# A change to a kernel

A Trainium2 kernel in Tile. Each change is traced through the code before it is run; then its result is given, and at the end why.

## The inputs

From the reference program:

~~~python
D_MODEL = 1024
BATCH = 1
SEQ = 256
DEPTH = 1
SSD_INNER = D_MODEL
SSD_HEAD_DIM = 64
SSD_HEADS = SSD_INNER // SSD_HEAD_DIM
SSD_GROUPS = 4
SSD_STATE = 128
SSD_CHUNK = 128
SSD_CONV = 4
SSD_BC = SSD_GROUPS * SSD_STATE
SSD_CONV_CH = SSD_INNER + 2 * SSD_BC
DT_MIN = 0.001
DT_MAX = 0.1
ATT_HEAD_DIM = 64
ATT_HEADS = D_MODEL // 128
ATT_INNER = ATT_HEADS * ATT_HEAD_DIM
Q_BLOCK = 128
N_GROUPS = 4
EXPERTS_PER_GROUP = 4
N_EXPERTS = N_GROUPS * EXPERTS_PER_GROUP
TOP_K = 2
EXPERT_FF = D_MODEL // 2
IN_SIZES = (SSD_INNER, SSD_CONV_CH, SSD_HEADS, ATT_INNER, ATT_INNER, ATT_INNER, ATT_HEADS, D_MODEL, D_MODEL)
N_IN = sum(IN_SIZES)
N_MOD = 6
DEEPNORM_ALPHA = (2 * DEPTH) ** 0.25
DEEPNORM_BETA = (8 * DEPTH) ** -0.25
LN_EPS = 1e-5
MLA_HEADS = 8
MLA_Q_RANK = 384
MLA_KV_RANK = 256
MLA_NOPE_DIM = 128
MLA_ROPE_DIM = 64
MLA_V_DIM = D_MODEL // MLA_HEADS
ROPE_THETA = 10000.0
DIL_GROUPS = ((128, 1), (512, 4), (2048, 16))
DIL_HEADS = 8
REL_BUCKETS = 32
def setup_inputs(seed=0):
    out = dict(first_inputs(seed))
    for name, value in second_inputs(seed + 1).items():
        if name != "x":
            out[name + "_2"] = value
    return out
def setup_inputs(seed=0):
    import zlib
    import numpy as np
    out = dict(_drawn_inputs(seed))
    spreads = {}
    factors = {'b_mod': 4.32,
     'conv_b': 6.065,
     'd_skip': 4.253,
     'ssd_norm_w': 5.117,
     'b_router_group': 6.068,
     'b_router_expert': 8.0,
     'b_ada_2': 4.324,
     'g_norm_mix_2': 8.0,
     'g_q_lat_2': 8.0,
     'g_kv_lat_2': 8.0,
     'rel_bias_2': 2.836,
     'g_norm_ffn_2': 7.043,
     'g_final_2': 2.773}
    for name, (base, spread) in spreads.items():
        noise = np.random.default_rng([zlib.crc32(name.encode()), seed]).standard_normal(out[name].shape)
        drawn = base * np.exp(spread * noise) if base else spread * noise
        out[name] = __import__('jax').numpy.asarray(drawn.astype(out[name].dtype))
    for name, factor in factors.items():
        out[name] = (out[name] * factor).astype(out[name].dtype)
    return out
~~~

## The kernel

This version passes the check below. Parts that the changes do not touch are left out, as marked.

~~~python
import math
from collections import deque
from contextlib import ExitStack
import numpy as np
import concourse.bass as bass
import concourse.tile as tile
from concourse import mybir
F32 = mybir.dt.float32
BF = mybir.dt.bfloat16
F32R = mybir.dt.float32r
I32 = mybir.dt.int32
AF = mybir.ActivationFunctionType
# ... lines 13 to 70 left out
    "norms": lambda i: columns(i["ssd_norm_w"], i["ln1_g"], i["ln1_b"], i["ln2_g"], i["ln2_b"], i["g_norm_mix_2"],
                               i["g_norm_ffn_2"], i["g_final_2"], i["g_q_lat_2"], i["g_kv_lat_2"]),
    "wr": lambda i: row_blocks(i["w_router_group"][0], i["w_router_expert"][0]),
    "wr2": lambda i: row_blocks(i["w_router_2"][0]),
    "b_ada_2": lambda i: columns(i["b_ada_2"]),
    "rel": lambda i: np.concatenate([i["rel_bias_2"], np.zeros((96, 24), np.float32)], 0),
}
ORDER = ("cond", "ident", "b_mod", "wdf", "rowb", "conv", "uincl", "uexcl", "mqk", "msl", "norms", "wr", "wr2", "b_ada_2", "rel",
         "band0", "band1", "pair16", "iota", "low", "diff", "freq", "perm")
WIDTH = {"cond": 16, "wdf": 192, "rowb": 76, "b_mod": 48, "conv": 80, "norms": 69, "wr": 160, "wr2": 128, "b_ada_2": 48,
         "rel": 24} | {k: v.shape[1] for k, v in host_consts().items()}
CONST_AT = {}
_at = 0
for _k in ORDER:
    CONST_AT[_k] = (_at, _at + WIDTH[_k])
    _at += WIDTH[_k]
def host_arrays(inputs):
    parts = host_consts()
    parts.update({k: f(inputs) for k, f in SMALL.items()})
    pos = inputs["positions_2"].reshape(256)
    kinds = [pos.reshape(256 // d, d).T.ravel() for d in (1, 4, 16)]
    keys = np.concatenate([np.concatenate([np.broadcast_to(np.roll(k, -8 * j), (32, 256)) for j in range(4)], 0)
                           for k in kinds], 1)
    queries = np.broadcast_to(np.concatenate(kinds)[None, :], (128, 768))
    return {"consts": np.ascontiguousarray(np.concatenate([parts[k] for k in ORDER], 1)),
            "pos": np.ascontiguousarray(np.concatenate([keys, queries, pos.reshape(2, 128).T], 1))}
def shaped(ap, shape):
    if len(shape) == 1:
        return ap
    names = "abcd"[:len(shape)]
    return ap.rearrange(f"p ({' '.join(names)}) -> p {' '.join(names)}", **{k: s for k, s in zip(names, shape)})
class Arena:
    def __init__(self, kernel, ap, n, plan):
        self.k, self.n, self.plan = kernel, n, plan
        self.at = {i: ap[:, i * U:(i + 1) * U] for i in range(n)}
        self.freed = {i: -1 for i in range(n)}
        self.event = 0
        self.stream, self.next, self.ready, self.lent = [], 0, deque(), []
        self.log = {"acts": [0], "cap": [n], "used": {}, "order": [], "reclaimed": -1}
        if plan is not None:
            self.stream = plan["order"]
            self.room = np.array(plan["cap"]) - np.array(plan["acts"])
    def extend(self, ap, n):
        for i in range(n):
            self.at[self.n + i] = ap[:, i * U:(i + 1) * U]
            self.freed[self.n + i] = self.event
        self.n += n
        self.tick(0)
    def lend(self, ap, n):
        for i in range(n):
            self.at["lent", i] = ap[:, i * U:(i + 1) * U]
            self.lent.append(("lent", i))
        if self.plan is not None:
            self.pump()
    def reclaim(self):
        self.log["reclaimed"] = self.event
        self.lent = []
    def tick(self, acts):
        self.event += 1
        self.log["acts"].append(self.log["acts"][-1] + acts)
        self.log["cap"].append(self.n)
        if self.plan is not None:
            self.pump()
    def pump(self):
        while self.next < len(self.stream):
            end = self.plan["used"][self.next]
            if self.lent and self.event < end <= self.plan["reclaimed"]:
                self.issue(end, self.lent.pop(0))
            elif self.event < end and self.room[self.event:end].min() >= 1:
                self.issue(end)
            else:
                return
    def issue(self, end, u=None):
        label = self.stream[self.next]
        src, a, b = self.k.source(*label)
        self.next += 1
        if u is None:
            u = self.pick()
            if self.plan is not None:
                self.room[self.event:end] -= 1
# ... lines 151 to 156 stand in the diff
        assert self.freed, "out of on-chip memory"
        u = min(self.freed, key=lambda i: (self.freed[i], i))
        del self.freed[u]
        return u
    def weights(self, *label):
        i = len(self.log["order"])
        self.log["order"].append(label)
        if self.plan is None:
            self.stream.append(label)
        if not self.ready:
            self.issue(self.event)
        got, u, t = self.ready.popleft()
        assert got == label, (got, label)
        return (u, i), t
    def used(self, w):
        u, i = w
        if isinstance(u, tuple):
            self.lent.append(u)
        else:
            self.freed[u] = self.event + 1
        self.log["used"][i] = self.event + 1
        self.tick(0)
    def take(self):
        u = self.pick()
        self.tick(1)
        return u
    def give(self, *us):
        for u in us:
            for w in u if isinstance(u, (list, tuple)) else (u,):
                self.freed[w] = self.event + 1
                self.tick(-1)
    def v(self, u, *shape, off=0):
        n = int(np.prod(shape))
        assert off + n <= U
        return shaped(self.at[u][:, off:off + n], shape)
class Kernel:
    def __init__(self, tc, I, out, dbg=None, plan=None):
        self.tc, self.nc, self.I, self.out, self.plan = tc, tc.nc, I, out, plan
        self.dbg = dbg or {}
        self.flip = 0
        self.waiting, self.side = deque(), deque()
    def banks(self, **n):
        if self.psum is not None:
            self.psum.close()
        self.psum = ExitStack()
        self.pspool = self.psum.enter_context(self.tc.tile_pool(name="psum", bufs=1, space=PSUM))
        self.nbanks = n
    def ps(self, tag="B"):
        return self.pspool.tile([128, 512], F32, tag=tag, name="ps" + tag, bufs=self.nbanks[tag])
    def tmp(self, n=512, dtype=F32, tag=None):
        return self.tmpp.tile([128, n], dtype, tag=tag or f"t{n}", name="tmp")
    def mm(self, out, lhsT, rhs, start, stop):
        self.nc.tensor.matmul(out, lhsT, rhs, start=start, stop=stop, skip_group_check=True)
    def tp(self, out, in_):
        n = in_.shape[0]
        self.nc.tensor.transpose(out, in_, self.ident[:n, :n])
    def copy(self, out, in_):
        self.flip ^= 1
        if self.flip:
            self.nc.vector.tensor_copy(out, in_)
        else:
            self.nc.scalar.activation(out, in_, AF.Copy)
    def affine(self, out, in_, scale, bias):
        self.flip ^= 1
        if self.flip:
            return self.nc.vector.tensor_scalar(out, in_, scale, bias, op0=OP.mult, op1=OP.add)
        return self.nc.scalar.activation(out, in_, AF.Identity, bias=bias, scale=scale)
    def scaled(self, out, in_, scale):
        self.flip ^= 1
        if self.flip:
            self.nc.vector.tensor_scalar(out, in_, scale, None, op0=OP.mult)
        else:
            self.nc.scalar.activation(out, in_, AF.Copy, scale=scale)
    def source(self, kind, name, *at):
        w = self.I[name]
        if kind == "block":
            col, ncols, k, n = at
            return w.rearrange("o (k p) n -> p (o k) n", p=128)[:, k:k + n, col:col + ncols], n, ncols
        if kind == "rows":
            return w.rearrange("o (k p) n -> p (o k) n", p=128)[:, at[0], None, :], 1, w.shape[2]
        if kind == "mod":
# ... lines 238 to 266 left out
    def split(self, hi, lo, src):
        self.nc.scalar.activation(hi, src, AF.Copy)
        self.nc.vector.tensor_tensor(lo, src, hi.bitcast(F32), op=OP.subtract)
    def split_block(self, name, col, body, ncols=512, kc=8):
        for k0 in range(0, kc, 4):
            u, t = self.A.weights("block", name, col, ncols, k0, 4)
            for k in range(4):
                hi, lo = (self.wr.tile([128, 512], F32R, tag=i, name=i)[:, :ncols] for i in ("wh", "wl"))
                self.split(hi, lo, t[:, k])
                body(k0 + k, (hi, lo))
# ... lines 277 to 283 left out
    def aside(self, n=None):
        while self.side and n != 0:
            if next(self.side[0], self) is self:
# ... lines 287 to 293 left out
    def steps_n3(self, x, name, col, ncols, emit, kc=8):
        p = [self.ps("A") for _ in range(2)]
        def body(k, w):
            for c in range(2):
                for n, (a, b) in enumerate(((0, 0), (1, 0), (0, 1))):
                    self.mm(p[c][:, :ncols], x[a][:, k, c * 128:c * 128 + 128], w[b], k == 0 and n == 0,
                            k == kc - 1 and n == 2)
        yield from self.split_block(name, col, body, ncols, kc)
        for c in range(2):
            emit(c, p[c][:, :ncols])
        yield
    def steps_t3(self, x, name, col, emit):
        p = [self.ps("A") for _ in range(2)]
        def body(k, w):
            for j in range(4):
                for n, (a, b) in enumerate(((0, 0), (0, 1), (1, 0))):
                    self.mm(p[j // 2][:, (j % 2) * 256:(j % 2) * 256 + 256], w[a][:, j * 128:j * 128 + 128], x[b][:, k, :],
                            j % 2 == 0 and k == 0 and n == 0, k == 7 and n == 2)
        yield from self.split_block(name, col, body)
        for j in range(4):
            emit(j, p[j // 2][:, (j % 2) * 256:(j % 2) * 256 + 256])
        yield
    def hilo(self, name, n=8):
        return tuple(self.xr.tile([128, n, 256], F32R, tag="x" + i, name=name + i) for i in "hl")
    def transpose_tok(self, src, nblk, emit):
        for k0 in range(0, nblk, 2):
            p = self.ps()
            for k in range(k0, min(k0 + 2, nblk)):
                for c in range(2):
                    self.tp(p[:, (k - k0) * 256 + c * 128:(k - k0) * 256 + c * 128 + 128],
                            src(c)[:, k * 128:k * 128 + 128])
                emit(k, p[:, (k - k0) * 256:(k - k0) * 256 + 256])
    def stats(self, src):
        nc = self.nc
        st = self.tmpp.tile([128, 2, 6], F32, tag="bnst", name="st")
        mv = self.tmpp.tile([128, 2], F32, tag="bnmv", name="mv")
        for i in range(2):
            nc.vector.bn_stats(st[:, i, :], src[:, i * 512:i * 512 + 512])
        nc.vector.bn_aggr(mv, st)
        return mv
    def rstd(self, var, eps, scale=1.0):
        nc = self.nc
        n = var.shape[-1]
        r, v, t = (self.tmpp.tile([128, n], F32, tag=f"{i}std{n}", name=i) for i in "rvt")
        nc.scalar.activation(r, var, AF.Abs_reciprocal_sqrt, bias=self.eps[eps], scale=scale)
        nc.vector.tensor_scalar(v, var, scale, eps, op0=OP.mult, op1=OP.add)
        nc.vector.scalar_tensor_tensor(t, r, -0.5, v, op0=OP.mult, op1=OP.mult)
        nc.vector.tensor_tensor(t, t, r, op=OP.mult)
        nc.vector.scalar_tensor_tensor(r, t, 1.5, r, op0=OP.add, op1=OP.mult)
        return r
    def layernorm(self, out, src):
        mv = self.stats(src)
        r = self.rstd(mv[:, 1:2], 1e-5)
        self.nc.vector.tensor_scalar(out, src, mv[:, 0:1], r, op0=OP.subtract, op1=OP.mult)
    def sumsq(self, out, src):
        nc = self.nc
        h = self.tmpp.tile([128, 2], F32, tag="sumsq", name="sumsq")
        for i in range(2):
            junk = self.tmp(512)
            nc.scalar.activation(junk, src[:, i * 512:i * 512 + 512], AF.Square, accum_out=h[:, i:i + 1])
        nc.vector.tensor_tensor(out, h[:, 0:1], h[:, 1:2], op=OP.add)
    def bcast(self, out, col):
        for k0 in range(0, 8, 4):
            p = self.ps()
            for k in range(k0, k0 + 4):
                self.mm(p[:, (k - k0) * 128:(k - k0) * 128 + 128],
                        col[:, k:k + 1].to_broadcast([128, 128]), self.ident, True, True)
            self.copy(out[:, k0 * 128:k0 * 128 + 512], p)
    def put(self, name, ap):
        if name in self.dbg:
            self.nc.sync.dma_start(self.dbg[name], ap)
    def setup(self, es, units):
        tc, nc, I = self.tc, self.nc, self.I
        self.cst = es.enter_context(tc.tile_pool(name="cst", bufs=1))
        self.tmpp = es.enter_context(tc.tile_pool(name="tmp", bufs=3))
        self.psum = None
        self.banks(A=4, B=4)
        arena = self.cst.tile([128, units * U], F32, name="arena")
        self.A = Arena(self, arena, units, self.plan)
        c = self.cst
# ... lines 374 to 381 stand in the diff
        self.conv_w = b["conv"][:, :64].rearrange("p (k c) -> p k c", k=4)
        self.conv_b = b["conv"][:, 64:]
        self.b_mod = [b["b_mod"], b["b_ada_2"]]
        self.ssdw, self.ln1g, self.ln1b, self.ln2g, self.ln2b, self.gmix, self.gffn, self.gfin = (
            b["norms"][:, 8 * i:8 * i + 8] for i in range(8))
        self.gq, self.gkv = b["norms"][:, 64:67], b["norms"][:, 67:69]
        self.sc = c.tile([128, 16], F32, name="sc")
        nc.scalar.activation(self.sc, b["cond"], AF.Silu)
        self.identb, self.uexb, self.mqkb, self.mslb = (c.tile([128, 128], BF, name=k + "b")
                                                        for k in ("ident", "uexcl", "mqk", "msl"))
        for t, k in ((self.identb, "ident"), (self.uexb, "uexcl"), (self.mqkb, "mqk"), (self.mslb, "msl")):
            nc.vector.tensor_copy(t, b[k])
        self.fold = b["mqk"][:, :32]
        nc.vector.tensor_tensor(self.fold, b["ident"][:, 0:32], b["ident"][:, 32:64], op=OP.add)
        for j in (64, 96):
            nc.vector.tensor_tensor(self.fold, self.fold, b["ident"][:, j:j + 32], op=OP.add)
        self.four = c.tile([128, 4], F32, name="four")
        nc.vector.tensor_scalar(self.four, self.c["iota"][:, 0:4], -1.0, 4.0, op0=OP.mult, op1=OP.add)
        self.ones = c.tile([128, 128], F32, name="ones")
        nc.vector.memset(self.ones, 1.0)
        self.onesb = c.tile([128, 128], BF, name="onesb")
        nc.vector.memset(self.onesb, 1.0)
        self.eps = {}
        for e in (1e-5, 1e-6):
            self.eps[e] = c.tile([128, 1], F32, name=f"eps{len(self.eps)}")
            nc.vector.memset(self.eps[e], e)
        self.mod = [c.tile([128, 6, 8], F32, name=f"mod{i}") for i in range(2)]
    def modulation(self, m, g):
        nc = self.nc
        p = self.ps("A")
        for k in range(8):
            u, t = self.A.weights("mod", "w_ada_2" if m else "w_mod", g, k)
            st = self.sc[:, m * 8 + k:m * 8 + k + 1].to_broadcast([128, 32])
            for j in range(4):
                self.nc.tensor.matmul(p[32 * j:32 * j + 32, :], st, t[:, j, :], start=k == 0, stop=k == 7,
                                      skip_group_check=True, tile_position=(0, 32 * j))
            self.A.used(u)
        self.modulation_end(m, g, p)
    def modulation_end(self, m, g, p):
        nc = self.nc
        row = self.tmp(512)
        nc.scalar.activation(row, p, AF.Copy)
        p2 = self.ps()
        for i in range(4):
            self.tp(p2[:, i * 128:i * 128 + 128], row[:, i * 128:i * 128 + 128])
        src = p2.rearrange("p (i j r) -> p j i r", i=4, j=4)[:, :, :, 0]
        dst = self.mod[m][:, 2 * g:2 * g + 2, :].rearrange("p v (h i) -> p (v h) i", i=4)
        bias = self.b_mod[m][:, 16 * g:16 * g + 16].rearrange("p (j i) -> p j i", i=4)
        nc.vector.tensor_tensor(dst, src, bias, op=OP.add)
    def modulation_steps(self, m, g, mine):
        nc, A = self.nc, self.A
        box = []
        def step(k):
            u, t = A.weights("mod", "w_ada_2" if m else "w_mod", g, k)
            if k == 0:
                box.append(A.take())
            acc = A.v(box[0], 4, 512)
            c = self.sc[:, m * 8 + k:m * 8 + k + 1]
            for j in range(4):
                if j < mine and k == 0:
                    nc.vector.tensor_scalar(acc[:, j], t[:, j], c, None, op0=OP.mult)
                elif j < mine:
                    nc.vector.scalar_tensor_tensor(acc[:, j], t[:, j], c, acc[:, j], op0=OP.mult, op1=OP.add)
                else:
                    o = acc[:, j] if k == 0 else t[:, j]
                    nc.scalar.activation(o, t[:, j], AF.Copy, scale=c)
                    if k:
                        nc.gpsimd.tensor_tensor(acc[:, j], acc[:, j], t[:, j], op=OP.add)
            A.used(u)
        def end():
            p = self.ps()
            for j in range(4):
                nc.tensor.matmul(p[32 * j:32 * j + 32, :], self.ones[:, 0:32], A.v(box[0], 4, 512)[:, j, :], start=True,
                                 stop=True, skip_group_check=True, tile_position=(0, 32 * j))
            A.give(box[0])
            self.modulation_end(m, g, p)
        return [lambda k=k: step(k) for k in range(8)] + [end]
    def fill(self, n=None):
        for _ in range(len(self.waiting) if n is None else min(n, len(self.waiting))):
            self.waiting.popleft()()
    def mixer1(self, es):
        tc, nc, I, A = self.tc, self.nc, self.I, self.A
        sp = es.enter_context(tc.tile_pool(name="m1", bufs=1))
        self.wr = es.enter_context(tc.tile_pool(name="wr1", bufs=WR))
        self.xr = es.enter_context(tc.tile_pool(name="xr1", bufs=1))
        self.negi = sp.tile([128, 64], F32, name="negi")
        nc.vector.tensor_scalar(self.negi, self.ident[:, :64], -1.0, None, op0=OP.mult)
        w_in = "w_in"
        X = self.X
        self.modulation(0, 0)
        xnu = A.take()
        XN = A.v(xnu, 2, 1024)
        HS = self.hilo("h1", 12)
        H = tuple(h[:, :8] for h in HS)
        for c in range(2):
            self.layernorm(XN[:, c], X[:, c])
        mod = self.mod[0]
        sc1 = sp.tile([128, 8], F32, name="sc1")
        nc.vector.tensor_scalar(sc1, mod[:, 1, :], 1.0, None, op0=OP.add)
        self.transpose_tok(lambda c: XN[:, c], 8, self.affine_split(H, sc1, mod[:, 0, :]))
        A.give(xnu)
        wdf = shaped(self.c["wdf"], (8, 24))
        wdh, wdl = (shaped(h[:, 8, :192], (8, 24)) for h in HS)
        self.split(wdh, wdl, wdf)
        p = self.ps()
        for c in range(2):
            for k in range(8):
                for n, (a, b) in enumerate(((0, wdh), (0, wdl), (1, wdh))):
                    self.mm(p[:, c * 24:c * 24 + 24], H[a][:, k, c * 128:c * 128 + 128], b[:, k, :],
                            k == 0 and n == 0, k == 7 and n == 2)
# ... lines 492 to 520 left out
        self.mm(p[:, 40:48], self.ones, AFt[:, 0, 16:24], False, False)
        self.mm(p[:, 48:64], self.ones, AFt[:, 0, 0:16], False, True)
# ... lines 523 to 658 left out
        for c in range(2):
# ... lines 660 to 663 left out
            for g0 in (0, 2):
                py = self.ps("L")
                for g in (g0, g0 + 1):
# ... lines 667 to 684 left out
                    next(att, None)
# ... lines 686 to 739 left out
        self.bcast(GT1, mod[:, 2, :])
# ... lines 741 to 792 left out
    def cols(self, at, n):
        return lambda k: self.blob[:, at + n * k:at + n * k + 32]
# ... lines 795 to 810 left out
    def route1(self, normed):
        nc, c, mod = self.nc, self.c, self.mod[0]
# ... lines 813 to 818 left out
        nc.vector.tensor_scalar(sc, mod[:, 4, :], 1.0, None, op0=OP.add)
        self.sums(self.rs[0], mod[:, 3, :], w, n)
        nc.vector.tensor_tensor(self.rs[0], self.rs[0], self.rowb[:, 56:76], op=OP.add)
        nc.vector.tensor_tensor(w3, w3, sc[:, :, None].to_broadcast([128, 8, n]), op=OP.mult)
        self.sums(self.rs[1], self.ones, w, n)
        if normed:
            nc.vector.tensor_copy(w2, w3)
        else:
            self.sums(self.rs[2], self.ln1b, w, n)
            nc.vector.tensor_tensor(w2, w3, self.ln1g[:, :, None].to_broadcast([128, 8, n]), op=OP.mult)
            self.sums(self.rs[3], self.ones, v2, n)
# ... lines 830 to 833 left out
    def route2(self):
        nc, c, mod = self.nc, self.c, self.mod[1]
# ... lines 836 to 838 left out
        nc.vector.scalar_tensor_tensor(self.gs, mod[:, 4, :], 1.0, self.gffn, op0=OP.add, op1=OP.mult)
        self.sums(self.rs, mod[:, 3, :], w, n)
# ... lines 841 to 861 left out
    def bias_load(self):
        self.pfu = self.A.take()
        self.nc.scalar.dma_start(self.A.v(self.pfu, 1538).bitcast(I32), self.I["pos"])
    def bias_setup(self, e2, steps):
        tc, nc, I, A = self.tc, self.nc, self.I, self.A
        sp = e2.enter_context(tc.tile_pool(name="bs", bufs=1))
        self.steps = [steps[:, 512 * i:512 * i + 512].bitcast(BF).rearrange("p (k q) -> p k q", k=8) for i in range(2)]
# ... lines 869 to 875 left out
        part = sp.tile([128, 24], BF, name="dpart")
        self.dtab = sp.tile([128, 3, 3, 4, 8], BF, name="dtab")
# ... lines 878 to 977 left out
    def slots(self, sp, mask, n_extra=0):
        nc = self.nc
        mb = sp.tile([128, 2, 16], BF, name="slotmask")
# ... lines 981 to 984 left out
        self.mm(p[:, 16:32], self.onesb, mb[:, 0], False, False)
        for c in range(2):
            self.mm(p[:, 32:48], self.onesb, mb[:, c], False, c == 1)
# ... lines 988 to 994 left out
    def moe1(self, es):
        tc, nc, I, A, X = self.tc, self.nc, self.I, self.A, self.X
# ... lines 997 to 999 left out
        mod = self.mod[0]
# ... lines 1001 to 1020 left out
        nc.vector.tensor_scalar(sc2, mod[:, 4, :], 1.0, None, op0=OP.add)
        aff = lambda o, p, k: self.affine(o, p, sc2[:, k:k + 1], mod[:, 3, k:k + 1])
# ... lines 1023 to 1134 left out
        for pr in range(9):
# ... lines 1136 to 1147 left out
            if pr == 0:
                with tc.issue_after(done.ins):
                    self.bcast(GT2, mod[:, 5, :])
# ... lines 1151 to 1175 left out
    def moe1_late(self, sp, parts, aff, late, most_i, GT2):
        tc, nc, I, A, X = self.tc, self.nc, self.I, self.A, self.X
# ... lines 1178 to 1181 left out
        with tc.If(n > 64):
# ... lines 1183 to 1187 left out
            with tc.For_i(0, 16, 1) as e:
                nc.sync.dma_start(gcol, dram[bass.ds(e, 1)].rearrange("o p c -> p (o c)"))
                h = []
                for w in (I["w_gate"], I["w_up"]):
# ... lines 1192 to 1205 left out
                wd = I["w_down"][0, bass.ds(e, 1)].rearrange("o (k p) n -> p (o k) n", p=128)
# ... lines 1207 to 1240 left out
    def mixer2(self, es):
        tc, nc, I, A, X = self.tc, self.nc, self.I, self.A, self.X
# ... lines 1243 to 1245 left out
        self.wr = e32.enter_context(tc.tile_pool(name="wr3", bufs=WR))
        self.xr = e32.enter_context(tc.tile_pool(name="xr3", bufs=1))
        mod = self.mod[1]
# ... lines 1249 to 1255 left out
        xnu, _, _ = self.rms_t(lambda gs: self.affine_split(H, gs, mod[:, 0, :]), sq, self.gmix, mod[:, 1, :])
# ... lines 1257 to 1280 left out
        for lo, hi, g, j0 in ((0, 384, self.gq, 0), (384, 640, self.gkv, 3)):
            n = hi - lo
            ss = sp.tile([128, 2], F32, name=f"ss{j0}")
            for c in range(2):
                junk = self.tmp(512)
                nc.scalar.activation(junk[:, :n], CQ[:, c, lo:hi], AF.Square, accum_out=ss[:, c:c + 1])
            r = self.rstd(ss, 1e-6, 1.0 / n)
            for c in range(2):
                nc.vector.tensor_scalar(CQ[:, c, lo:hi], CQ[:, c, lo:hi], r[:, c:c + 1], None, op0=OP.mult)
            self.transpose_tok(lambda c: CQ[:, c, lo:hi], n // 128,
# ... lines 1291 to 1414 left out
        nc.scalar.dma_start(A.v(pu, 2048), I["consts"][:, CONST_AT["perm"][0]:])
# ... lines 1416 to 1494 left out
        self.bcast(GT1, mod[:, 2, :])
# ... lines 1496 to 1507 left out
    def moe2(self, es):
        tc, nc, I, A, X = self.tc, self.nc, self.I, self.A, self.X
        sp = es.enter_context(tc.tile_pool(name="m4", bufs=1))
        rg = es.enter_context(tc.tile_pool(name="ring4", bufs=2))
        mod = self.mod[1]
# ... lines 1513 to 1556 left out
        for e in range(16):
            if e % 4 == 0:
# ... lines 1559 to 1563 left out
                    nc.vector.tensor_tensor(aff, aff, b16(rinv), op=OP.mult)
                for k0 in (0, 4):
                    p = self.ps()
                    for k in range(k0, k0 + 4):
                        o = p[:, (k - k0) * 128:(k - k0) * 128 + 128]
                        for c in range(2):
                            self.mm(o, X[:, c, k * 128:k * 128 + 128], S[:, c].rearrange("p e s -> p (e s)"), c == 0, c == 1)
                        done = self.affine(XE[:, k], o, self.gs[:, k:k + 1], mod[:, 3, k:k + 1])
            es_ = slice(e % 4 * 32, e % 4 * 32 + 32)
            h = []
            for w in ("w_gate_2", "w_up_2"):
                p = self.ps()
                for k in range(8):
                    u, wt = A.weights("row", w, e, k)
                    for j in range(4):
                        self.mm(p[32 * j:32 * j + 32], XE[:, k, es_], wt[:, j, :], k == 0, k == 7)
                    A.used(u)
                h.append(p)
            if e == 0:
                with tc.issue_after(done.ins):
                    bu = A.take()
                    GT2, GF = A.v(bu, 512), A.v(bu, 1024, off=1024)
                    self.bcast(GF, mod[:, 5, :])
                    for hf in range(2):
                        r = slice(64 * hf, 64 * hf + 64)
                        nc.vector.tensor_copy(GT2[r], GF[r, hf * 512:hf * 512 + 512])
                    self.bcast(GF, self.gfin)
            sg = self.tmp(512)
            nc.scalar.activation(sg, h[0], AF.Silu)
            nc.vector.tensor_tensor(sg, sg, h[1], op=OP.mult)
            p = self.ps()
            for f in range(4):
                self.tp(p[:, f * 128:f * 128 + 128], sg[:, f * 128:f * 128 + 128])
            hT = self.tmp(512)
            self.copy(hT, p)
            p = self.ps()
            sg4 = self.tmp(256)
            for c in range(2):
                nc.gpsimd.tensor_scalar(sg4[:, c * 128:c * 128 + 128].rearrange("p (r s) -> p r s", r=4),
                                        S[:, c, e % 4, None, :].to_broadcast([128, 4, 32]), aff[:, c, e:e + 1], None, op0=OP.mult)
                self.tp(p[:, c * 128:c * 128 + 128], sg4[:, c * 128:c * 128 + 128])
            og = self.tmp(256)
            self.copy(og, p[:, :256])
            pd = self.ps()
            for i in range(8):
                u, wt = A.weights("halves", "w_down_2", e, i)
                for hf in range(2):
                    for r in range(2):
                        kk = 8 * r + i
                        q = 2 * hf + r
                        self.mm(pd[32 * q:32 * q + 32], hT[:, (kk % 4) * 128 + (kk // 4) * 32:(kk % 4) * 128 + (kk // 4) * 32 + 32],
                                wt[:, r, hf * 512:hf * 512 + 512], i == 0, i == 7)
                A.used(u)
            ye = self.tmp(512)
            nc.vector.tensor_tensor(ye, pd, GT2, op=OP.mult)
            for c in range(2):
                for hf in range(2):
                    r = slice(64 * hf, 64 * hf + 64)
                    self.mm(acc[c][hf], og[r, c * 128:c * 128 + 128], ye[r], e == 0, e == 15)
        for c in range(2):
            for hf in range(2):
                cs = slice(hf * 512, hf * 512 + 512)
                nc.vector.tensor_tensor(X[:, c, cs], X[:, c, cs], acc[c][hf], op=OP.add)
            s = self.tmpp.tile([128, 1], F32, tag="ssq", name="s")
            self.sumsq(s, X[:, c])
            r = self.rstd(s, 1e-6, 1.0 / 1024)
            nc.vector.scalar_tensor_tensor(X[:, c], X[:, c], r, GF, op0=OP.mult, op1=OP.mult)
            nc.sync.dma_start(self.out[0, c * 128:c * 128 + 128, :], X[:, c])
        A.give(bu, hu)
    def load_x(self):
        self.xu = self.A.pick()
        self.X = self.A.v(self.xu, 2, 1024)
        for c in range(2):
            self.nc.sync.dma_start(self.X[:, c], self.I["x"][0, c * 128:c * 128 + 128, :])
        self.A.tick(1)
class Planned(Exception):
    pass
def trace(tc, I, out, phases, dbg, plan):
    K = Kernel(tc, I, out, dbg, plan)
    with ExitStack() as es:
        K.setup(es, UNITS)
        K.load_x()
        K.A.pump() if plan is not None else None
        if 1 in phases:
            with ExitStack() as e1:
                K.mixer1(e1)
        else:
            for m, g in {2: ((0, 1), (0, 2), (1, 0)), 3: ((1, 0),), 4: ((1, 1), (1, 2))}[phases[0]]:
                K.modulation(m, g)
            if phases[0] == 2:
                prs, part = K.route1(True)
                for i in range(4):
                    part(i // 2, i % 2 * 4)
                K.nc.vector.tensor_copy(K.q, K.route_end(prs, 20))
        if 2 in phases or 3 in phases:
            with ExitStack() as e2:
                if 2 in phases:
                    K.moe1(e2)
                else:
                    K.bias_load()
                    for f in K.bias_setup(e2, K.A.v(K.A.take(), 1024)):
                        f()
        if 3 in phases:
            K.mixer2(es)
        if 4 in phases:
            K.moe2(es)
        K.psum.close()
        if plan is None:
            raise Planned(K.A.log)
def build(tc, I, out, phases=(1, 2, 3, 4), dbg=None):
    import concourse.bacc as bacc
    nc = bacc.Bacc("TRN2", target_bir_lowering=False, num_devices=1)
    dram = lambda n, ap, kind: nc.dram_tensor(n, ap.shape, ap.dtype, kind=kind).ap()
    I0 = {n: dram("plan_" + n, ap, "ExternalInput") for n, ap in I.items()}
    try:
        with tile.TileContext(nc) as t0:
            trace(t0, I0, dram("plan_out", out, "ExternalOutput"), phases, None, None)
    except Planned as e:
        plan = e.args[0]
    trace(tc, I, out, phases, dbg, plan)
UNITS, EXT, WR, LENT = 18, 5, 4, 2
_INS = ['x', 'w_mod', 'w_in', 'w_ssd_o', 'w_att_o', 'w_o', 'w_gate', 'w_up', 'w_down', 'w_ada_2', 'w_in_2', 'w_uq_2', 'w_ukv_2',
        'w_out_2', 'w_gate_2', 'w_up_2', 'w_down_2']
def kernel(**inputs):
    import concourse.bacc as bacc
    from concourse.bass_utils import run_bass_kernel_spmd
    nc = bacc.Bacc("TRN2", target_bir_lowering=False, num_devices=1)
    given = {n: np.ascontiguousarray(inputs[n]) for n in _INS}
    given.update(host_arrays(inputs))
    arrays, I = {}, {}
    for n, a in given.items():
        arrays[f"in_{n}_dram"] = a
        I[n] = nc.dram_tensor(f"in_{n}_dram", a.shape, mybir.dt.from_np(a.dtype), kind="ExternalInput").ap()
    out = nc.dram_tensor("out_0_dram", (1, 256, 1024), F32, kind="ExternalOutput").ap()
    with tile.TileContext(nc) as tc:
        build(tc, I, out)
    r = run_bass_kernel_spmd(nc, [arrays], core_ids=[0])
    return r.results[0]["out_0_dram"]
~~~

## The check

Each version is built for the chip and then run in the instruction-level simulator with its race detector on. The run must end, and the outputs must be finite and agree with the reference within bounds. A version can fail by a data race, a semaphore race, a deadlock, NaN or inf, wrong values, a read of memory that it has not written, or a refusal by the build. The simulator fills memory that was never written with NaN and refuses most reads of bytes that still belong to an earlier tile. Tile gives a tile its slot at its first write; tiles of one tag take their slots in the order in which the code first writes them, while other ready work may be reordered; a deadlock over slots is found when the kernel is built.

## Change 1, to the kernel above

~~~diff
--- before.py
+++ after.py
@@ -151,6 +151,9 @@
         t = shaped(self.at[u][:, :a * b], (a, b))
         self.k.nc.sync.dma_start(t, src)
         self.ready.append((label, u, t))
+        if self.next in self.k.later:
+            lo, hi = self.k.later.pop(self.next)
+            self.k.nc.sync.dma_start(self.k.blob[:, lo:hi], self.k.I["consts"][:, lo:hi])
     def pick(self):
         if self.plan is None:
             self.freed[self.event % self.n] = 0
@@ -374,8 +377,8 @@
         n_blob = CONST_AT["perm"][0]
         blob = c.tile([128, n_blob], F32, name="blob")
         cut = (0, CONST_AT["b_mod"][0], CONST_AT["norms"][0], n_blob)
-        for lo, hi in zip(cut, cut[1:]):
-            nc.scalar.dma_start(blob[:, lo:hi], I["consts"][:, lo:hi])
+        nc.scalar.dma_start(blob[:, :cut[1]], I["consts"][:, :cut[1]])
+        self.later = {6: cut[1:3], 8: cut[2:4]}
         self.blob, self.route = blob, None
         b = self.c = {k: blob[:, lo:hi] for k, (lo, hi) in CONST_AT.items() if hi <= n_blob}
         self.ident, self.uincl, self.rowb = b["ident"], b["uincl"], b["rowb"]
~~~

### Trace

1. Hunk 1, in `Arena.issue`: after the weight DMA and `self.ready.append`, if `self.next` is a key of `self.k.later`, a sync-queue DMA writes `blob[:, lo:hi]`. Hunk 2, in `setup`: the three scalar-queue loads of `blob` become one, columns 0 to `cut[1]`. The other two ranges go into `self.later = {6: cut[1:3], 8: cut[2:4]}`. No pool tag, PSUM bank or shape changes.

2. Ranges. `cut = (0, b_mod start, norms start, n_blob)`. `ORDER` begins cond (16), ident (128), so `cut[1]` is 144. `cut[1:3]` holds b_mod, wdf, rowb, conv, uincl, uexcl, mqk and msl. `cut[2:4]` runs from norms through freq, iota included. Together with the first load they cover 0 to `n_blob` with no gap or overlap. Each slice unpacks into `lo, hi`, so the key and tuple forms are sound.

3. Do the keys fire, once, in both traces? `issue` does `self.next += 1` before the test. In the planning trace, `modulation(0, 0)` calls `weights` for k=0..7 and each calls `issue`. `next` is 6 at k=5 and 8 at k=7, and `pop` removes each key. `modulation_end` then reads `b_mod` after both. In the planned trace, `load_x` ends in `tick(1)`, which pumps. The earliest possible firing is there, since `setup` calls neither `pump`, `tick` nor `weights`, and `Arena.__init__` does not pump. `self.k.later` exists by then, so there is no missing attribute.

4. Operands of the new DMA: DRAM `consts` to SBUF `blob`, both F32, equal columns, 128 partitions, issued from sync. The Trainium skill's DMA page places plain loads on SP or ACT, so this is legal. Space is unchanged.

5. Who reads `blob` before `load_x`? The rest of `setup` is printed. `nc.scalar.activation(self.sc, b["cond"], AF.Silu)` reads columns 0 to 16, written by the remaining load. `nc.vector.tensor_copy(t, b[k])` runs for four keys. Trip 1, "ident", reads 16 to 144: written. Trip 2, "uexcl", lies inside `cut[1:3]`. Its only writer is now the DMA in `issue`, which comes after `setup` in program order. Trips 3 and 4, "mqk" and "msl", are in the same range.

6. Could the scheduler place the late DMA ahead of those copies? Dependencies are taken from the order in which the code is traced: the copy reads, then the DMA writes. That is a write-after-read edge, and the DMA waits for the copy. So no race arises, and the copy always sees the bytes as they were. `cst` has `bufs=1`, and `blob` follows `arena` in it; nothing printed wrote these columns earlier. They are never-written memory on every schedule, filled with NaN.

7. Is it harmless for the copied constants? `self.uexb`, `self.mqkb` and `self.mslb` are made once here, and no printed line rewrites them. The later DMA restores `blob` but not these BF copies.

8. The fold: `self.fold = b["mqk"][:, :32]` is written from ident columns, which are loaded. Then the DMA at key 6 covers mqk and overwrites the 32 columns with the raw constant. Any later use of `self.fold` would get mqk values: finite but wrong. This is a second fault, met later.

9. `self.four` reads `self.c["iota"][:, 0:4]`, in the range of key 8. It too is read before its writer, so `four` is built from unwritten bytes. The aliases for norms, conv and b_mod only form views in `setup`; their printed engine reads in `modulation_end` and `mixer1` come after the DMAs.

10. Queue order: the late loads sit behind six and eight weight loads on sync. Readers after them get tracked dependencies on the write, and no slot is awaited by these DMAs, so no cycle follows. The waits that go with the removed scalar loads are exactly those that ordered the `uexcl`, `mqk`, `msl` and `iota` reads.

11. Weighing: the `uexcl` copy reads bytes never written, on every schedule, before any weight is used. NaN spreading from `uexb` and `four` would be its consequence, and the lost fold comes after it. The forecast is a read of never-written memory at trip 2 of the copy loop, with a NaN report as the nearest alternative description.

Verdict before the run: it reads memory that it has not written, or goes out of bounds (chance of passing: 2 in 100).

### Result

The version read memory that it had not written, or went out of bounds.

~~~text
RuntimeError: Attempt to read data for sbuf tensor blob_65 (id: 7) accessed memory that's uninitialized
~~~

## Trying a fix

Step 5 found this fault: `blob_65` in the message is `blob`, and the uninitialized bytes are those of "uexcl", read by the copy loop. Steps 8 and 9 name the same slip in `self.fold` and `self.four`, so all of these computations must follow the key-8 load.

~~~diff
--- before.py
+++ after.py
@@ -155,4 +155,6 @@
             lo, hi = self.k.later.pop(self.next)
             self.k.nc.sync.dma_start(self.k.blob[:, lo:hi], self.k.I["consts"][:, lo:hi])
+            if not self.k.later:
+                self.k.derive()
     def pick(self):
         if self.plan is None:
@@ -393,12 +395,14 @@
         self.identb, self.uexb, self.mqkb, self.mslb = (c.tile([128, 128], BF, name=k + "b")
                                                         for k in ("ident", "uexcl", "mqk", "msl"))
-        for t, k in ((self.identb, "ident"), (self.uexb, "uexcl"), (self.mqkb, "mqk"), (self.mslb, "msl")):
-            nc.vector.tensor_copy(t, b[k])
         self.fold = b["mqk"][:, :32]
-        nc.vector.tensor_tensor(self.fold, b["ident"][:, 0:32], b["ident"][:, 32:64], op=OP.add)
-        for j in (64, 96):
-            nc.vector.tensor_tensor(self.fold, self.fold, b["ident"][:, j:j + 32], op=OP.add)
         self.four = c.tile([128, 4], F32, name="four")
-        nc.vector.tensor_scalar(self.four, self.c["iota"][:, 0:4], -1.0, 4.0, op0=OP.mult, op1=OP.add)
+        def derive():
+            for t, k in ((self.identb, "ident"), (self.uexb, "uexcl"), (self.mqkb, "mqk"), (self.mslb, "msl")):
+                nc.vector.tensor_copy(t, b[k])
+            nc.vector.tensor_tensor(self.fold, b["ident"][:, 0:32], b["ident"][:, 32:64], op=OP.add)
+            for j in (64, 96):
+                nc.vector.tensor_tensor(self.fold, self.fold, b["ident"][:, j:j + 32], op=OP.add)
+            nc.vector.tensor_scalar(self.four, self.c["iota"][:, 0:4], -1.0, 4.0, op0=OP.mult, op1=OP.add)
+        self.derive = derive
         self.ones = c.tile([128, 128], F32, name="ones")
         nc.vector.memset(self.ones, 1.0)
~~~

`derive` runs once, when the key-8 pop empties `later`, so every copied constant, the fold and `four` follow both loads in traced order. Weight k=7 of the first `modulation` guarantees that point before `modulation_end`. The `mqk` copy still precedes the fold. Tiles stay allocated in `setup`, so space is unchanged. The remaining risk is a first write to `cst` tiles from inside `mixer1` in the planning trace, which seems small. Chance of passing: 88 in 100.

The patched version passed the check.

The run confirms that moving these reads behind the late loads cures the fault, though the patched version was not run on a chip. The cause places the bytes in "uexcl", but the message names no column. It also says all "must follow the key-8 load": only `four` reads that range. `self.fold` is not the "same slip": it reads loaded ident columns and was overwritten. The moved lines were not tested separately.

## Why change 1 failed

The rule comes from the stated check: a version can fail by a read of memory that it has not written, and a VectorE read such as these is refused. Tile orders a read only behind writers traced before it, so a later load gives it nothing to wait on. The three loads traced ahead of these lines protected them in the passing kernel. For `fold`, the rule is that the last traced write decides what later readers see.

A chip would be harmed too (not run): by the code, `uexb`, `mqkb`, `mslb` and `four` would be built from whatever SBUF held.

The trace in hindsight. The forecast named the real fault. Steps 5 and 6 decided it: the copies are traced before any writer of their columns.

Step 10 overstates: the removed loads' waits are "exactly those that ordered the `uexcl`, `mqk`, `msl` and `iota` reads". They also ordered later reads, such as those of b_mod, wdf and norms, which the late DMAs now order. Step 9 misplaces some reads: `modulation_end` reads b_mod, but the printed lines of `mixer1` read only wdf of the late columns, and the printed engine reads of norms stand in later code such as `route1`, `route2` and `moe2`. No engine read of conv is printed. The printed reads still come after the late DMAs, so its conclusion stands for them.

The overwritten `fold` of step 8 is a real second fault. The patched version does not have it, since `fold` is written after both late loads. The result settles that the read fails before any NaN is reported. It does not settle which read was met first, so the forecast's trip 2 is not confirmed.

To carry over. When a constant load is moved later in the traced program, list every engine read of its columns that still stands before the new load, and every in-place write into those columns that the late load would overwrite.
